# A change to a kernel

A Trainium2 kernel in Tile. Each change is traced through the code before it is run; then its result is given, and at the end why.

## The inputs

From the reference program:

~~~python
D_MODEL = 1024
BATCH = 1
SEQ = 512
DEPTH = 2
N_MEM = 256
XA_HEADS = 4
XA_HD = D_MODEL // XA_HEADS
W_A = D_MODEL
H_A = 8
HD_A = W_A // H_A
CONV_A = 4
C_RG = 8.0
W_B = D_MODEL // 2
POOL_WINDOWS = (2, 4, 8, 16)
G_B = len(POOL_WINDOWS)
HD_B = W_B // G_B
IN_AB = 2 * W_A + W_B
OUT_AB = W_A + W_B
CONV_C = 31
D_FF = 3 * D_MODEL
CONV_F = 3
EPS = 1e-6
N_EVEN = (DEPTH + 1) // 2
N_ODD = DEPTH // 2
kernel_name = "hybrid_rglru_pool_conformer_xattn_convffn"
~~~

The reference program's inputs, by name, type and shape:

~~~text
x: float32 [1, 512, 1024]
mem: float32 [1, 256, 1024]
ab_norm: float32 [1, 1024]
ab_w_in: float32 [1, 1024, 2560]
a_conv_w: float32 [1, 4, 1024]
a_conv_b: float32 [1, 1024]
a_gate_x_w: float32 [1, 8, 128, 128]
a_gate_x_b: float32 [1, 1024]
a_gate_a_w: float32 [1, 8, 128, 128]
a_gate_a_b: float32 [1, 1024]
a_lambda: float32 [1, 1024]
b_group_w: float32 [1, 4, 128, 128]
b_group_b: float32 [1, 512]
b_scale: float32 [1, 512]
ab_w_out: float32 [1, 1536, 1024]
c_norm: float32 [1, 1024]
c_w_pw1: float32 [1, 1024, 2048]
c_b_pw1: float32 [1, 2048]
c_dw_w: float32 [1, 31, 1024]
c_dw_b: float32 [1, 1024]
c_ln_g: float32 [1, 1024]
c_ln_b: float32 [1, 1024]
c_w_pw2: float32 [1, 1024, 1024]
c_b_pw2: float32 [1, 1024]
xa_norm: float32 [2, 1024]
xa_mem_norm: float32 [2, 1024]
xa_wq: float32 [2, 1024, 1024]
xa_wk: float32 [2, 1024, 1024]
xa_wv: float32 [2, 1024, 1024]
xa_wo: float32 [2, 1024, 1024]
f_norm: float32 [2, 1024]
f_w_up: float32 [2, 1024, 6144]
f_dw_w: float32 [2, 3, 3072]
f_dw_b: float32 [2, 3072]
f_w_down: float32 [2, 3072, 1024]
final_norm: float32 [1024]
~~~

## The kernel

This version passes the check below. Parts that the changes do not touch are left out, as marked.

~~~python
from contextlib import ExitStack
import numpy as np
import concourse.bass as bass
import concourse.tile as tile
from concourse import mybir
from concourse._compat import with_exitstack
from concourse.masks import make_identity
F32 = mybir.dt.float32
F32R = mybir.dt.float32r
AF = mybir.ActivationFunctionType
ALU = mybir.AluOpType
P = 128
T = 512
TC = 384
D = 1024
C = D // P
M = 256
HEADS = 4
D_FF = 3 * D
CF = D_FF // P
NG = 6
GC = CF // NG
EPS = 1e-6
AHEAD = 100
PAIRED = (0, 4, 1, 5, 2, 6, 3, 7)
ORDERED = {mybir.EngineType.PE, mybir.EngineType.Activation, mybir.EngineType.DVE, mybir.EngineType.Pool}
# ... lines 27 to 41 stand in the diff
_COL = {}
_n = 0
for _name, _w in _PARAMS:
    _COL[_name] = _n
    _n += _w
NPAR = _n
@with_exitstack
def trunk(ctx: ExitStack, tc: tile.TileContext, I: dict, out: list):
    nc = tc.nc
    V, A, G, PE = nc.vector, nc.scalar, nc.gpsimd, nc.tensor
# ... lines 52 to 55 left out
    wp = ctx.enter_context(tc.tile_pool(name="w", bufs=4))
    tmp = ctx.enter_context(tc.tile_pool(name="tmp", bufs=8))
    small = ctx.enter_context(tc.tile_pool(name="small", bufs=8))
    psum = ctx.enter_context(tc.tile_pool(name="ps", bufs=5, space=bass.MemoryType.PSUM))
    stat = ctx.enter_context(tc.tile_pool(name="stat", bufs=1, space=bass.MemoryType.PSUM))
    aux = ctx.enter_context(tc.tile_pool(name="aux", bufs=2, space=bass.MemoryType.PSUM))
    uid, fetched = [0], [None, None]
    def nm(s):
        uid[0] += 1
        return f"{s}_{uid[0]}"
    def act_r():
        return act.tile([P, T], F32R, tag="act", name=nm("act"))
    def act_f():
        return act.tile([P, T], F32, tag="act", name=nm("actf"))
# ... lines 70 to 73 left out
    def tmp_f(n=T):
        return tmp.tile([P, n], F32, tag="tmp", name=nm("tmp"))
    def main_ps():
        return psum.tile([P, T], F32, tag="mm", name=nm("mm"))
    def aux_ps():
        return aux.tile([P, T], F32, tag="aux", name=nm("aux"))
    wide = [True, 0]
    def mm_ps():
        wide[1] += 1
        return aux_ps() if wide[0] and wide[1] % 7 in (2, 5) else main_ps()
    def stat_ps():
        return stat.tile([P, T], F32, tag="stat", name=nm("stat"))
    eps = cpool.tile([P, 1], F32, tag="eps", name="eps")
    G.memset(eps, EPS)
    A.activation(small.tile([P, 1], F32, tag="warm", name="warm", bufs=1), eps, AF.Copy)
    par = cpool.tile([P, NPAR], F32, tag="par", name="par")
    A.dma_start(par[:, : 3 * C], I["params"][:, : 3 * C])
    xall = xpool.tile([P, C, T], F32, tag="x", name="x")
    X = [xall[:, c] for c in range(C)]
    def col(name, i=0):
        j = _COL[name] + i
        return par[:, j : j + 1]
    onesf = cpool.tile([P, P], F32, tag="onesf", name="onesf")
    G.memset(onesf, 1.0 / D)
    fourth = cpool.tile([P, P], F32, tag="fourth", name="fourth")
    G.memset(fourth, 1.0 / 32)
    unit = cpool.tile([P, P], F32, tag="unit", name="unit")
    G.memset(unit, 1.0)
    ones = cpool.tile([P, P], F32R, tag="ones", name="ones")
    V.tensor_copy(ones, onesf)
    idle = stat_ps()
    for _ in range(10):
# ... lines 106 to 109 left out
    for t in range(16):
        G.memset(invt[:, t : t + 1], 1.0 / (t + 1))
    def load_w(src=None, eng=None, raw=None, parts=1, ahead=AHEAD, park=False):
        with tc.high_priority(ahead):
            if raw is None:
                raw = wp.tile([P, D], F32, tag="raw", name=nm("raw"), bufs=3)
                fetched[0] = nc.sync.dma_start(raw, src)
            if park:
                both = [split(raw[:, i : i + T], None, None, eng) for i in (0, T)]
                return [b[0] for b in both], [b[1] for b in both]
            hi = wp.tile([P, D], F32R, tag="whi", name=nm("whi"))
            lo = wp.tile([P, D], F32R, tag="wlo", name=nm("wlo"))
            n = D // parts
            for i in range(0, D, n):
                split(raw[:, i : i + n], hi[:, i : i + n], lo[:, i : i + n], eng)
        return hi, lo
    def split(src, hi=None, lo=None, eng=None):
        hi = act_r() if hi is None else hi
        lo = act_r() if lo is None else lo
        A.activation(hi, src, AF.Copy)
        fetched[1] = (eng or V).tensor_tensor(lo, src, hi.bitcast(F32), op=ALU.subtract)
        return hi, lo
    def add(out, a, b):
        V.tensor_tensor(out, a, b, op=ALU.add)
# ... lines 134 to 140 left out
        V.tensor_tensor(lo, src, hi.bitcast(F32), op=ALU.subtract)
        return hi, lo
    def mm3(ps, w, x, first, last):
        (wh, wl), (xh, xl) = w, x
        PE.matmul(ps, wh, xh, start=first, stop=False)
        PE.matmul(ps, wh, xl, start=False, stop=False)
        PE.matmul(ps, wl, xh, start=False, stop=last)
# ... lines 148 to 157 left out
    def blk(w, i, n=P):
        hi, lo = (w.hi, w.lo) if isinstance(w, Piece) else w
        if isinstance(hi, list):
            hi, lo, i = hi[i // T], lo[i // T], i % T
        return hi[:, i : i + n], lo[:, i : i + n]
    class Norm:
        due = None
        def __init__(self, gain):
            self.gain, self.x, self.ss, self.n = gain, [None] * C, None, 0
        def feed(self, c):
            g = col(self.gain[0], self.gain[1] + c)
            hi, lo = act_r(), act_r()
            A.activation(hi, X[c], AF.Copy, scale=g)
            self.last = V.scalar_tensor_tensor(lo, X[c], g, hi.bitcast(F32), op0=ALU.mult, op1=ALU.subtract)
            self.x[c] = (hi, lo)
            sq = tmp_f()
            A.activation(sq, X[c], AF.Square)
            if self.ss is None:
                self.ss = sq
            else:
                new = tmp_f()
                V.tensor_tensor(new, self.ss, sq, op=ALU.add)
                self.ss = new
# ... lines 181 to 183 left out
    class Scaled:
        def __init__(self, gain):
            self.gain, self.x, self.ss, self.copied = gain, [None] * C, None, []
        def feed(self, c):
            sq = tmp_f()
            self.square = A.activation(sq, X[c], AF.Square).ins
            if self.ss is not None:
                V.tensor_tensor(sq, self.ss, sq, op=ALU.add)
            self.ss = sq
        def scale(self):
            self.sums()
            self.spread()
        def sums(self):
            self.d = token_scale(self.ss, onesf)
        def spread(self):
            self.r = aux_ps()
            PE.matmul(self.r, unit, self.d, start=True, stop=True)
        def split(self, c):
            self.scaled(c)
            self.high(c)
            self.low(c)
        def scaled(self, c):
            self.x[c] = act_f()
            V.scalar_tensor_tensor(
                self.x[c], X[c], col(self.gain[0], self.gain[1] + c), self.r, op0=ALU.mult, op1=ALU.mult
            )
        def high(self, c):
            hi = act_r()
            self.copied.append(A.activation(hi, self.x[c], AF.Copy).ins)
            self.x[c] = self.x[c], hi
        def low(self, c):
            self.x[c] = low(*self.x[c])
    def mean_all(s, n=T):
        return mean_of(split(s, act_r()[:, :n], act_r()[:, :n]), n)
    def mean_of(parts, n=T):
        hi, lo = parts
        ps = stat_ps()
        PE.matmul(ps[:, :n], ones, hi, start=True, stop=False)
        PE.matmul(ps[:, :n], ones, lo, start=False, stop=True)
        return ps
    def rstd(s, n=T, keep=False):
        return scale_of(mean_all(s, n), n, keep)
    def quarters(ps, xs):
        def quarter(j):
            n = len(xs) - 4 + j
            return PE.matmul(ps[32 * j : 32 * j + 32], onesf[:, :32], xs[n], start=n < 4, stop=n >= 4)
        with tc.issue_after(quarter(3).ins):
            for j in range(3):
                quarter(j)
    def total(ps, out):
        f = tmp_f()
        A.activation(f, ps, AF.Copy)
        PE.matmul(out, fourth, f, start=True, stop=True)
        return out
    def scale_of(ps, n=T, keep=False):
        sd = tmp_f(n)
        A.activation(sd, ps[:, :n], AF.Sqrt, bias=eps)
        r = small.tile([P, n], F32, tag="rs" if keep else "r", name=nm("r"), bufs=1)
        V.reciprocal(r, sd)
        return r
    def token_sums(s, weight):
        ps = stat_ps()
# ... lines 246 to 248 left out
    def token_scale(s, weight):
        ps = token_sums(s, weight)
        rt = small.tile([P, 4], F32, tag="rtok", name=nm("rtok"), bufs=2)
        A.activation(rt, ps[:, :4], AF.Sqrt, bias=eps)
        V.reciprocal(rt, rt)
        d = tmp_f()
# ... lines 255 to 259 left out
    def project(w, i, xs):
        ps = mm_ps()
        for k in range(C):
            mm3(ps, blk(w, k * P), xs[k], k == 0, k == C - 1)
        if Norm.due:
            Norm.due.r = rstd(Norm.due.ss)
            Norm.due = None
        return ps
    def project_all(ws, xs):
        ps = [mm_ps() for _ in ws]
        for k in range(C):
            for w, p in zip(ws, ps):
                mm3(p, blk(w, k * P), xs[k], k == 0, k == C - 1)
        return ps
    class Memory:
        r = rt = None
        def __init__(self, layer, eng=None, load=True):
            self.layer, self.eng = layer, eng
            self.m = [big_f(), big_f()]
            self.xs = [None, None]
            if load:
                for h in range(2):
                    nc.sync.dma_start(self.m[h], I["mem"][h])
        def operand(self, h, js=range(4)):
            hi, lo = self.xs[h] = self.xs[h] or (big_r(), big_r())
            for j in js:
                at = slice(j * M, (j + 1) * M)
                g = col("xa_mem_norm", self.layer * C + h * 4 + j)
                A.activation(hi[:, at], self.m[h][:, at], AF.Copy, scale=g)
                V.scalar_tensor_tensor(
                    lo[:, at], self.m[h][:, at], g, hi[:, at].bitcast(F32), op0=ALU.mult, op1=ALU.subtract
                )
        def outputs(self):
            self.k = [(big_r(), big_r()) for _ in range(2)]
            self.v = [(big_r(), big_r()) for _ in range(2)]
        def squares(self):
# ... lines 296 to 298 left out
            yield
# ... lines 300 to 302 left out
            yield
        def scales(self):
            ps = stat_ps()
# ... lines 306 to 308 left out
            A.activation(Memory.rt, ps[:, :2], AF.Sqrt, bias=eps)
            V.reciprocal(Memory.rt, Memory.rt)
            self.d = tmp_f(M)
# ... lines 312 to 315 left out
        def spread(self):
            ps = stat_ps()
            PE.matmul(ps[:, :M], unit, self.d, start=True, stop=True)
            Memory.r = small.tile([P, M], F32, tag="rs", name="rs", bufs=1)
            A.activation(Memory.r, ps[:, :M], AF.Copy)
        def chunk(self, c, at=0, n=M):
            return blk(self.xs[c // 4], (c % 4) * M + at, n)
        def key_piece(self, n, **how):
            w = load_w(I["wk"][self.layer * C + n], self.eng, **how)
            Memory.fetched = fetched[0]
            return w
        def keys(self, n, w=None):
            ps = self.products(w or self.key_piece(n))
            split(ps[:, :M], *self.key(n))
        def key(self, n):
            return blk(self.k[n // 4], (n % 4) * M, M)
        def products(self, w, ps=None, ks=range(C)):
# ... lines 333 to 336 left out
        def piece(self, i, **how):
            w = load_w(I["wv"][self.layer * C + i], self.eng, **how)
            Memory.fetched = fetched[0]
            return w
        def sums(self, nh, ps, ready=()):
            for kp in range(4):
                w = ready[kp] if kp < len(ready) else self.piece(nh * 4 + kp)
                for i in range(2):
                    k = 2 * kp + i
                    xs = [self.chunk(k, kc * P, P) for kc in range(2)]
                    hi, lo = blk(w, i * T, T)
                    for j, x in ((0, hi), (1, hi), (0, lo)):
                        for p, m in zip(ps, xs):
                            PE.matmul(p, m[j], x, start=k == 0 and j == 0 and x is hi, stop=k == C - 1 and x is lo)
                    yield
        def scaled(self, nh, ps):
            for kc in range(2):
                hi, _ = blk(self.v[kc], nh * T, T)
# ... lines 355 to 359 left out
    def attention(layer, norm, mem, nxt, six):
        q, o, es, ps, acc = [None] * C, [None] * C, {}, {}, {}
        rq = small.tile([P, 8], F32, tag="rq", name=nm("rq"), bufs=1)
        def query(n, w):
            ps = mm_ps()
            for i, k in enumerate(PAIRED):
                mm3(ps, blk(w, k * P), norm.x[k], i == 0, i == C - 1)
            return ps
        def token_norm():
            t = token_sums(norm.ss, onesf)
            A.activation(rq[:, :4], t[:, :4], AF.Sqrt, bias=eps)
# ... lines 371 to 374 left out
        def score(h, half):
            ps = aux_ps()
            for j in range(2):
                qc = 2 * half + j
# ... lines 379 to 385 left out
            e = tmp_f()
# ... lines 387 to 391 left out
            V.tensor_tensor(mx, mx, rq[:, 2 * half : 2 * half + 2], op=ALU.mult)
            yield
            sm = small.tile([P, 2], F32, tag="sm", name=nm("sm"))
            for j in range(2):
                qc = 4 + 2 * half + j
                A.activation(
                    e[:, j * M : (j + 1) * M], e[:, j * M : (j + 1) * M], AF.Exp,
                    bias=mx[:, j : j + 1], scale=rq[:, qc : qc + 1], accum_out=sm[:, j : j + 1],
                )
            yield
# ... lines 402 to 404 left out
            es.setdefault(h, []).append(e)
            yield
        def scores(h):
            for half in range(2):
                for _ in score(h, half):
                    pass
        def transpose(h):
            ps[h] = [aux_ps(), aux_ps()]
            for kc, pt in enumerate(ps[h]):
# ... lines 414 to 416 left out
        def turned(h):
            hs = [high(pt) for pt in ps[h]]
            ps[h] = [low(*x) for x in zip(ps[h], hs)]
        def mix(h):
            outs = []
            for d in range(2):
                outs.append(mm_ps())
                for kc in range(2):
                    mm3(outs[d], blk(mem.v[kc], (2 * h + d) * P), ps[h][kc], kc == 0, kc == 1)
            return outs
        def mixed(h):
            for d, out in enumerate(mix(h)):
                o[2 * h + d] = split(out)
        def back(n, ks):
            if n not in acc:
                acc[n] = mm_ps(), wo.get(n) or load_w(I["wo"][layer * C + n])
# ... lines 433 to 438 left out
        with tc.high_priority(AHEAD):
            w = [Piece(I["wq"][layer * 2 + n]) for n in range(2)]
# ... lines 441 to 443 left out
            pairs = [Blocks(I["wfour"][layer * 3 + i], [0]) for i in range(3)]
# ... lines 445 to 452 left out
        def begin(i, name):
            if i < 3:
                pairs[i].high(name)
            elif name != "s3":
                n = 0 if name == "a11" else 4
                wo[n] = Piece(I["wo"][layer * C + n])
                wo[n].high()
        def end(i, name):
            if i < 3:
                pairs[i].low(name)
            elif name != "s3":
                wo[0 if name == "a11" else 4].low()
        def unit(i, before):
# ... lines 466 to 468 left out
            f, g, u, v = tmp_f(), tmp_f(), tmp_f(), tmp_f()
# ... lines 470 to 473 left out
            for _ in before:
# ... lines 475 to 477 left out
            if i:
# ... lines 479 to 482 left out
                for k in range(2):
                    o[2 * i - 2 + k] = split(out[k])
# ... lines 485 to 537 left out
        with tc.manual_schedule(engines=ORDERED):
            first = query(0, w[0])
# ... lines 540 to 581 left out
    class Seven:
        B11, B21, B22, T1, T2, T3, T4 = range(7)
        def __init__(self, norm, n=4):
# ... lines 585 to 589 left out
        def sums(self, k):
# ... lines 591 to 600 left out
            at = slice(k * M, (k + 1) * M)
# ... lines 602 to 609 left out
        def product(self, ps, w, j, first=True):
# ... lines 611 to 619 left out
    class Blocks:
# ... lines 621 to 630 left out
        def high(self, name):
# ... lines 632 to 641 left out
            at = {"a11": slice(0, T), "a12": slice(T, D)}.get(name)
            if at:
                self.w[name] = self.hi[:, at], self.lo[:, at]
# ... lines 645 to 648 left out
        def block(self, name):
            return getattr(self, {"a12": "a12", "a22": "a22", "s1": "z"}.get(name, "r"))
        def low(self, name):
            hi, lo = self.w[name]
            V.tensor_tensor(lo, self.block(name), hi.bitcast(F32), op=ALU.subtract)
            if name == "a11":
                G.dma_start(self.r, self.z, accum_op=ALU.add)
            elif name == "a22" and not self.ring:
                G.dma_start(self.z, self.a22, accum_op=ALU.add)
            elif name == "s3":
                G.dma_start(self.r, self.a22, accum_op=ALU.add)
                if self.ring:
                    G.dma_start(self.z, self.a22, accum_op=ALU.add)
            elif name == "s2":
                G.dma_start(self.r, self.a12, accum_op=ALU.add)
    def ffn(layer, norm, nxt, seven):
        ys = {}
        class Down:
            def __init__(self, g, j):
                self.g, self.j = g, j
            def load(self):
                self.w = Piece(I["wdown"][(layer * NG + self.g) * (C // 2) + self.j], big_f())
# ... lines 671 to 679 left out
        pairs = {c: Blocks(I["wpair"][layer * (CF - GC) + c - GC]) for c in range(GC, CF)}
# ... lines 681 to 687 left out
        def gating(c, f, g, ps, u3):
            y = tmp_f()
            dw = lambda j: col("f_dw_w", (layer * 3 + j) * CF + c)
            V.tensor_tensor(g, g, norm.r, op=ALU.mult)
            A.activation(y, g, AF.Identity, scale=dw(2), bias=col("f_dw_b", layer * CF + c))
            yield
            add(f[:, :M], ps, u3)
            V.tensor_tensor(f, f, norm.r, op=ALU.mult)
            for s in (1, 2):
                V.scalar_tensor_tensor(y[:, s:], g[:, : T - s], dw(2 - s), y[:, s:], op0=ALU.mult, op1=ALU.add)
            yield
            A.activation(y, y, AF.Gelu_apprx_tanh)
            yield
# ... lines 701 to 703 left out
            yield
            V.tensor_tensor(ys[c][1], y, ys[c][0].bitcast(F32), op=ALU.subtract)
        def unit(c):
# ... lines 707 to 709 left out
            f, g, u, v = tmp_f(), tmp_f(), tmp_f(), tmp_f()
# ... lines 711 to 734 left out
            if c in downs:
                due = downs[c].out(0, aux_ps())
# ... lines 737 to 761 left out
            if c in downs:
                due = downs[c].out(1, aux_ps())
        def opening():
            nonlocal left, due
            norm.r, ps, y = None, {}, [None] * GC
            def start(i):
                ps[i] = main_ps()
                x = w.pop(0)
                for k in range(C):
                    mm3(ps[i], blk(x, k * P), norm.x[k], k == 0, k == C - 1)
            def fetch(i):
                w.append(Piece(I["wup"][(layer * 2 + i % 2) * GC + i // 2]))
                w[-1].high()
            def gate(c):
                g = tmp_f()
                V.tensor_tensor(g, ps.pop(2 * c), norm.r, op=ALU.mult)
                y[c] = tmp_f()
                dw = lambda j: col("f_dw_w", (layer * 3 + j) * CF + c)
                A.activation(y[c], g, AF.Identity, scale=dw(2), bias=col("f_dw_b", layer * CF + c))
                yield
                for s in (1, 2):
                    V.scalar_tensor_tensor(
                        y[c][:, s:], g[:, : T - s], dw(2 - s), y[c][:, s:], op0=ALU.mult, op1=ALU.add
                    )
                yield
                A.activation(y[c], y[c], AF.Gelu_apprx_tanh)
                yield
                V.tensor_tensor(y[c], y[c], norm.r, op=ALU.mult)
            def values(c):
                V.tensor_tensor(y[c], ps.pop(2 * c + 1), y[c], op=ALU.mult)
# ... lines 792 to 795 left out
            ss = split(norm.ss)
# ... lines 797 to 799 left out
            for name in ("a11", "a22", "a12"):
                high(first, name)
                low(first, name)
            norm.r = scale_of(mean_of(ss))
# ... lines 804 to 807 left out
            g = gate(0)
            next(g)
            high(first, "s3")
            high(first, "s1")
            next(g)
            low(first, "s3")
            next(g)
            low(first, "s1")
# ... lines 816 to 824 left out
            g = gate(1)
            next(g)
            high(first, "s2")
            next(g)
            low(first, "s2")
# ... lines 830 to 842 left out
            g = gate(2)
# ... lines 844 to 850 left out
            downs[first].load()
# ... lines 852 to 855 left out
            downs[first].w.high()
            g = gate(3)
# ... lines 858 to 860 left out
            downs[first].w.low()
# ... lines 862 to 865 left out
            def rest():
                values(3)
                yield
# ... lines 869 to 871 left out
        first, second = GC, GC + 1
        with tc.high_priority(AHEAD):
            w = [Piece(I["wup"][(layer * 2 + k) * GC]) for k in range(2)]
# ... lines 875 to 877 left out
        with tc.issue_after(Memory.fetched.ins):
            pairs[first].load()
            pairs[first].load_second()
        with tc.manual_schedule(engines=ORDERED):
            opening()
            for c in range(GC, CF):
                unit(c)
            due()
            for _ in left:
                pass
        if nxt:
            mem = Memory(1)
            mem.operand(0)
# ... lines 891 to 897 stand in the diff
            for j in range(C // 2):
                for i in range(2):
                    downs[CF + j].out(i, mm_ps())()
            return mem, parked
        else:
            finish([ys[(NG - 1) * GC + k] for k in range(GC)], downs[CF].w)
    def finish(y, w):
        w = [w] + [load_w(I["wdown"][(2 * NG - 1) * (C // 2) + j]) for j in range(1, C // 2)]
        gains = big_f()
        nc.sync.dma_start(gains, I["final_norm"])
        ss, st, xt = None, stat_ps(), big_f()
        for n in range(C):
# ... lines 910 to 913 left out
            if n % 4 == 1:
                at, h = aux_ps(), n // 4
                for i in range(4):
                    PE.transpose(at[:, i * P : (i + 1) * P], X[4 * h + i][:, TC:], ident)
                A.activation(xt[:, h * T : (h + 1) * T], at, AF.Copy)
            V.tensor_tensor(x, x, ps, op=ALU.add)
            sq = tmp_f(TC)
# ... lines 921 to 923 left out
            if 0 < n < C - 1:
                V.tensor_tensor(sq, sq, ss, op=ALU.add)
            if n < C - 1:
                ss = sq
        sm = small.tile([P, 5], F32, tag="smt", name="smt", bufs=1)
        H = T // 2
        def last(j):
            at = slice(j * H, (j + 1) * H)
# ... lines 932 to 934 left out
            V.tensor_tensor(xt[:, at], xt[:, at], ps, op=ALU.add)
            f = tmp_f(H)
            A.activation(f, xt[:, at], AF.Square, accum_out=sm[:, j : j + 1])
            (V if j == 3 else G).tensor_tensor(xt[:, at], xt[:, at], gains[:, at], op=ALU.mult)
            if j:
                V.tensor_tensor(sm[:, j : j + 1], sm[:, j - 1 : j], sm[:, j : j + 1], op=ALU.add)
        last(0)
        n_b = TC // P
        for j in range(n_b):
            for s, first in ((ss, True), (sq, False)):
                PE.matmul(st[:, j : j + 1], s[:, j * P : (j + 1) * P], onesf[:, :1], start=first, stop=not first)
        rt = small.tile([P, 4], F32, tag="rtok", name=nm("rtok"), bufs=2)
        A.activation(rt[:, :n_b], st[:, :n_b], AF.Sqrt, bias=eps)
        V.reciprocal(rt[:, :n_b], rt[:, :n_b])
        d = tmp_f(TC)
# ... lines 950 to 953 left out
        last(1)
        r = aux_ps()[:, :TC]
        PE.matmul(r, unit, d, start=True, stop=True)
        rs = tmp_f(TC)
        A.activation(rs, r, AF.Copy)
        for n in range(C):
            x, g = X[n][:, :TC], col("final_norm", n)
            if n in (1, 4):
                A.activation(x, x, AF.Copy, scale=g)
                G.tensor_tensor(x, x, rs, op=ALU.mult)
# ... lines 964 to 968 left out
            if n == 2:
                last(2)
            elif n == 5:
                last(3)
        A.activation(sm[:, 4:], sm[:, 3:4], AF.Sqrt, bias=eps, scale=1.0 / D)
# ... lines 974 to 978 left out
    def mixer(norm, nxt):
        gw = {}
        h_of, y = [None] * C, [None] * (C + 4)
        def load_in(kind, c):
            at = {"gate": 0, "rec": C, "pool": 2 * C}[kind]
            return load_w(I["win"][at + c])
        def rec(c, xr):
            ps = project(load_in("rec", c), c, norm.x)
            A.activation(xr, ps, AF.Identity, scale=col("a_conv_w", 3 * C + c), bias=col("a_conv_b", c))
            for s in (1, 2, 3):
                V.scalar_tensor_tensor(
                    xr[:, s:], ps[:, : T - s], col("a_conv_w", (3 - s) * C + c), xr[:, s:], op0=ALU.mult, op1=ALU.add
                )
            return split(xr)
        def gates(b, xr, xs):
            if b % 2 == 0:
                gw[b // 2] = load_w(I["wgates"][b // 2])
            ga, gx, a = big_f(), big_f(), big_f()
            for i in range(2):
                c = 2 * b + i
                for g, at, k in ((ga, T, C), (gx, 0, 0)):
                    ps = mm_ps()
                    mm3(ps, blk(gw[b // 2], at + c % 4 * P), xs[i], True, True)
                    A.activation(g[:, i * T : (i + 1) * T], ps, AF.Tanh, bias=hb[:, k + c : k + c + 1], scale=0.5)
            V.scalar_tensor_tensor(gx, gx, 1.0, xr, op0=ALU.add, op1=ALU.mult)
            for i in range(2):
                at, c = slice(i * T, (i + 1) * T), 2 * b + i
                l, n = lc[:, c : c + 1], ln[:, c : c + 1]
                A.activation(a[:, at], ga[:, at], AF.Exp, scale=l, bias=l)
                A.activation(ga[:, at], ga[:, at], AF.Tanh, scale=n, bias=n)
            for i in range(2):
                at = slice(i * T, (i + 1) * T)
                sq = tmp_f()
                A.activation(sq, a[:, at], AF.Square)
                V.scalar_tensor_tensor(ga[:, at], sq, 1.0, ga[:, at], op0=ALU.add, op1=ALU.mult)
            A.activation(ga, ga, AF.Sqrt, scale=0.25)
            V.tensor_tensor(gx, gx, ga, op=ALU.mult)
            for i in range(2):
                at = slice(i * T, (i + 1) * T)
                V.tensor_tensor_scan(gx[:, at], a[:, at], gx[:, at], 0.0, op0=ALU.mult, op1=ALU.add)
                h_of[2 * b + i] = gx[:, at]
        def gate_branch(c):
            ps = project(load_in("gate", c), c, norm.x)
            y[c] = tmp_f()
            A.activation(y[c], ps, AF.Gelu_apprx_tanh)
        def gated(c):
            G.tensor_tensor(y[c], y[c], h_of[c], op=ALU.mult)
            y[c] = split(y[c])
        pooled = [None] * 4
        def pool(g):
            w = WINDOWS[g]
            ps = project(load_in("pool", g), g, norm.x)
            z = tmp_f(T + 16)
            G.memset(z[:, :16], 0.0)
            A.activation(z[:, 16:], ps, AF.Copy)
            s, step = z, 1
            while step < w:
                new = tmp_f(T + 16)
                at = 2 * step - 1
                G.tensor_tensor(new[:, at:], s[:, at:], s[:, at - step : T + 16 - step], op=ALU.add)
                s, step = new, 2 * step
            return g, w, s, ps
        def pool_end(g, w, s, ps):
            p = tmp_f()
# ... lines 1043 to 1045 left out
            pooled[g] = split(p)
        def pool_map(g):
            ps = mm_ps()
            mm3(ps, blk(wg, g * P), pooled[g], True, True)
            f = tmp_f()
            V.tensor_scalar(f, ps, col("b_group_b", g), col("b_scale", g), op0=ALU.add, op1=ALU.mult)
            y[C + g] = split(f)
        def recs(b):
            xr = big_f()
            xs = [rec(2 * b + i, xr[:, i * T : (i + 1) * T]) for i in range(2)]
            return b, xr, xs
        r0 = recs(0)
        behind = fetched[1].ins
# ... lines 1059 to 1062 left out
        with tc.issue_after(behind):
# ... lines 1064 to 1082 left out
            at = _COL["a_gate_x_b"]
            V.tensor_scalar(hb, par[:, at : at + 2 * C], 0.5, None, op0=ALU.mult)
# ... lines 1085 to 1092 left out
        gated(1)
# ... lines 1094 to 1098 left out
        wg = load_w(I["wpool"])
        pool_map(0)
        gated(3)
        pool_map(1)
        gate_branch(4)
        gated(0)
        pool_end(*pool(3))
        gates(*r3)
        gated(4)
        gated(2)
        gate_branch(5)
        gated(5)
# ... lines 1111 to 1114 left out
        gated(6)
        gated(7)
        for j in range(C // 2):
            ps = [mm_ps(), mm_ps()]
            for kg in range(3):
                w = load_w(I["wout"][j * 3 + kg])
# ... lines 1121 to 1125 left out
                n = j + 4 * i
                V.tensor_tensor(X[n], X[n], ps[i], op=ALU.add)
                nxt.feed(n)
            if j == 0:
                six = Seven(nxt, 3)
            if j < 3:
                for _ in six.sums(j):
                    pass
        wide[0] = False
        return six
# ... lines 1136 to 1162 stand in the diff
            n = 4 * PE_GROUPS[c]
            taps[c] = big_f()[:, : n * 32].rearrange("p (a b) -> p a b", b=32)
            first = _COL["c_dw_pe"] + c * 32
            w = par[:, first : first + n]
            G.tensor_tensor(
                taps[c], fold.unsqueeze(1).broadcast_to([P, n, 32]), w.unsqueeze(2).broadcast_to([P, n, 32]), op=ALU.mult
            )
        def conv_pe(c):
            accs[c] = aux_ps()
            def tile(g, j):
                s = 4 * g
                return PE.matmul(
                    accs[c][32 * j : 32 * j + 32, s:], taps[c][:, 4 * g + j], hs[c][1][j][:, : T - s],
                    start=s == 0, stop=g == PE_GROUPS[c] - 1,
                )
            with tc.issue_after(tile(0, 3).ins):
                for g in range(PE_GROUPS[c]):
# ... lines 1180 to 1226 stand in the diff
                norm.high(c)
                if c + 1 < C:
# ... lines 1229 to 1276 stand in the diff
                    next(steps, None)
            go(2)
            quarters(mu, outs)
            f = tmp_f()
            A.activation(f, mu, AF.Copy)
            ready.append(mem.piece(6))
            go(1)
            mean, var, sqs = aux_ps(), aux_ps(), []
            PE.matmul(mean, fourth, f, start=True, stop=True)
            for c in range(C):
                V.tensor_tensor(outs[c], outs[c], mean, op=ALU.subtract)
                sqs.append(tmp_f())
                A.activation(sqs[c], outs[c], AF.Square)
                if c == 3:
                    go(3)
                    quarters(var, sqs)
            A.activation(small.tile([P, 1], F32, tag="warm", name="root2", bufs=1), sqs[7][:, :1], AF.Sqrt)
            ready.append(mem.piece(7))
            go(1)
            quarters(var, sqs)
            f = tmp_f()
            A.activation(f, var, AF.Copy)
            go(1)
            root = stat_ps()
            for j in range(4):
                PE.matmul(root[:, j : j + 1], f[:, j * P : (j + 1) * P], fourth[:, :1], start=True, stop=True)
            rt = small.tile([P, 4], F32, tag="rtok", name=nm("rtok"), bufs=2)
            A.activation(rt, root[:, :4], AF.Sqrt, bias=eps)
            A.activation(small.tile([P, 1], F32, tag="warm", name="silu", bufs=1), eps, AF.Silu)
            V.reciprocal(rt, rt)
            d = tmp_f()
            V.tensor_tensor(
                d.rearrange("p (a b) -> p a b", a=4), ident.unsqueeze(1).broadcast_to([P, 4, P]),
# ... lines 1310 to 1312 left out
            steps = mem.sums(1, ps[1], ready[4:])
            go(2)
            r = aux_ps()
            PE.matmul(r, unit, d, start=True, stop=True)
            go(8)
            def scaled(c):
                if c < C:
                    V.tensor_tensor(outs[c], outs[c], r, op=ALU.mult)
            def silu(c):
                if c < C:
                    A.activation(outs[c], outs[c], AF.Silu, scale=col("c_ln_g", c), bias=col("c_ln_b", c))
            def halves(raw):
                return [(raw[:, i : i + T], high(raw[:, i : i + T])) for i in (0, T)]
            def lows(parts):
                return [list(x) for x in zip(*[low(*b) for b in parts])]
            raws = []
            for n in range(2):
                raws.append(wp.tile([P, D], F32, tag="raw", name=nm("raw"), bufs=3))
                nc.sync.dma_start(raws[n], I["pw2"][PAIRED[n]])
# ... lines 1332 to 1336 left out
            for c in range(C):
                hi = high(outs[c])
                scaled(c + 3)
                xs[c] = low(outs[c], hi)
# ... lines 1341 to 1343 left out
                if c == 0:
                    pw.append(lows(parts))
                elif c == 1:
                    pw.append(load_w(I["pw2"][PAIRED[2]]))
                elif c == 5:
                    mem.scaled(1, ps[1])
            mem.eng = None
        wide[0] = True
        def finish(n, ps):
            V.scalar_tensor_tensor(X[n], ps, col("c_b_pw2", n), X[n], op0=ALU.add, op1=ALU.add)
            nxt.feed(n)
        six = Seven(nxt, 3)
        for n, ps in zip(PAIRED, project_all(pw, xs)):
            finish(n, ps)
        for n in PAIRED[3:]:
            if n == 5:
                for _ in six.sums(0):
                    pass
            finish(n, project(load_w(I["pw2"][n]), n, xs))
            if n in (5, 6):
                for _ in six.sums(n - 4):
# ... lines 1365 to 1368 left out
    mem = Memory(0, load=False)
    m = mem.m
    with tc.manual_schedule(engines=ORDERED | {mybir.EngineType.SP}):
        raws, ready = [], []
        def fetch(n, at=slice(0, D)):
            if n == len(raws):
                raws.append(wp.tile([P, D], F32, tag="raw", name=nm("raw"), bufs=3))
            nc.sync.dma_start(raws[n][:, at], I["wv"][n][:, at])
        def half(n, i):
            if n == len(ready):
                ready.append(tuple(wp.tile([P, D], F32R, tag=t, name=nm(t)) for t in ("whi", "wlo")))
            split(*[x[:, i * T : (i + 1) * T] for x in (raws[n], *ready[n])])
        for i in range(2):
            nc.sync.dma_start(m[0][:, i * M : (i + 1) * M], I["mem"][0][:, i * M : (i + 1) * M])
            fetch(0, slice(i * T, (i + 1) * T))
        nc.sync.dma_start(m[0][:, T:], I["mem"][0][:, T:])
        for i in range(2):
            fetch(1, slice(i * T, (i + 1) * T))
        nc.sync.dma_start(m[1], I["mem"][1])
        fetch(2)
        ps = [[mm_ps(), mm_ps()] for _ in range(2)]
        steps = mem.sums(0, ps[0], ready)
        for k in range(C):
            mem.operand(k // 4, [k % 4])
            half(k // 2, k % 2)
# ... lines 1394 to 1396 left out
            if k == 3:
                nc.sync.dma_start(X[0], I["x"][0])
            elif k == 5:
                for c in (1, 2):
                    nc.sync.dma_start(X[c], I["x"][c])
        next(steps, None)
        late = [load_w(raw=raws[4])]
# ... lines 1404 to 1406 left out
        for c in (3, 4, 5):
            nc.sync.dma_start(X[c], I["x"][c])
        mem.outputs()
        steps = mem.sums(1, ps[1], late)
        late.append(load_w(raw=raws[5]))
        next(sq)
        for _ in range(4):
            next(steps)
        late.append(load_w(raw=raws[6]))
        mem.scales()
        late.append(load_w(raw=raws[7]))
        w = [Piece(I["wk"][0])]
        w[0].high()
        next(steps)
        mem.spread()
        w[0].low()
        for c in (6, 7):
            nc.sync.dma_start(X[c], I["x"][c])
# ... lines 1425 to 1428 left out
        w.append(Piece(I["wk"][1]))
        w[1].high()
        w[1].low()
        nc.sync.dma_start(par[:, 3 * C :], I["params"][:, 3 * C :])
# ... lines 1433 to 1438 left out
        for n, cs in enumerate(((), (), (), (0, 1), (2,), (3, 4), (5, 6), (7,))):
            now = mem.products(w[n], ks=range(4))
            if n == 3:
                n0.spread()
# ... lines 1443 to 1445 left out
            if n + 2 < C:
                w.append(Piece(I["wk"][n + 2]))
# ... lines 1448 to 1467 left out
        split(held[:, :M], *mem.key(n))
# ... lines 1469 to 1473 left out
    mem, parked = ffn(0, n2, n3, attention(0, n1, mem, n2, six))
    six = conformer(n3, n4, mem, parked)
    ffn(1, n5, None, attention(1, n4, mem, n5, six))
def _cols(w):
    k, n = w.shape
    return w.reshape(k // P, P, n // P, P).transpose(2, 1, 0, 3).reshape(n // P, P, k)
def _pairs(w, rows):
    k, n = w.shape
    g = k // (rows * P)
    return w.reshape(g, rows, P, n // (2 * P), 2 * P).transpose(0, 3, 2, 1, 4).reshape(g, n // (2 * P), P, rows * 2 * P)
def _fours(g, v):
    return np.concatenate([g[:, :, :T], v[:, :, :T], v[:, :, T:], g[:, :, T:]], axis=2)
def _layout(inputs):
# ... lines 1487 to 1493 stand in the diff
    wout = a["ab_w_out"][0]
    wout = np.concatenate([wout[: D // 2], wout[D:], wout[D // 2 : D]], axis=0)
    wv = a["xa_wv"].reshape(2, 4, 2, P, 2, T).transpose(0, 4, 1, 3, 2, 5).reshape(2 * C, P, D)
    up = a["f_w_up"]
    return {
        "x": a["x"][0].T.reshape(C, P, T),
        "mem": a["mem"][0].T.reshape(2, 4, P, M).transpose(0, 2, 1, 3).reshape(2, P, 4 * M),
        "params": np.concatenate(params, axis=1),
        "win": _cols(a["ab_w_in"][0]),
# ... lines 1503 to 1510 left out
        "pw1": _cols(a["c_w_pw1"][0]),
# ... lines 1512 to 1517 left out
        "wup": np.concatenate([_cols(w[:, at : at + GC * P]) for w in up for at in (0, CF * P)]),
# ... lines 1519 to 1522 left out
def kernel(**inputs):
# ... lines 1524 to 1531 left out
    shapes = {"out": (C, P, TC), "last": (T - TC, D)}
# ... lines 1533 to 1537 left out
    return np.concatenate([r["out"].reshape(D, TC).T, r["last"].reshape(T - TC, D)], axis=0).reshape(1, T, D)
~~~

## The check

Each version is built for the chip and then run in the instruction-level simulator with its race detector on. The run must end, and the outputs must be finite and agree with the reference within bounds. A version can fail by a data race, a semaphore race, a deadlock, NaN or inf, wrong values, a read of memory that it has not written, or a refusal by the build. The simulator fills memory that was never written with NaN and refuses most reads of bytes that still belong to an earlier tile. Tile gives a tile its slot at its first write; tiles of one tag take their slots in the order in which the code first writes them, while other ready work may be reordered; a deadlock over slots is found when the kernel is built. The race detector takes semaphore waits and drains, with what follows from them, as order. Queue order serves between TensorE's matmuls and transposes, except in the row-tile case below; on another engine it does not order a compute instruction's write after an earlier compute instruction's read, whatever the distance. It also counts as data races, when nothing orders them, two engines on one PSUM bank and 32-partition quadrant, reads included; two matmuls from different row tiles of one tiling mode into one bank and quadrant; and two Pool instructions in which different Q7 cores both read or both write the same 16 partitions, the cores being counted from each operand's start partition. A wait on an engine's compute instruction covers its earlier compute instructions. Most reads of SBUF or PSUM bytes last written under another tensor's name are refused, padding included.

## Change 1, to the kernel above

~~~diff
--- before.py
+++ after.py
@@ -27,15 +27,15 @@
 URGENT = 600
 C_RG = 8.0
 TAPS = 31
-PE_GROUPS = [2, 2, 2, 2, 2, 2, 2, 8]
-N_POOL = [5] * 7 + [0]
-LAG = 5
-KE = 4
+PE_GROUPS = [0, 0, 4, 0, 4, 0, 2, 6]
+N_POOL = 5
+KE = 3
+PARKED = 4
 WINDOWS = (2, 4, 8, 16)
 _PARAMS = [
     ("xa_mem_norm", 2 * C), ("ab_norm", C), ("a_conv_w", 4 * C), ("a_conv_b", C), ("a_gate_x_b", C), ("a_gate_a_b", C),
     ("a_lambda", C), ("b_group_b", 4), ("b_scale", 4), ("c_norm", C), ("c_b_pw1", 2 * C),
-    ("c_dw_w", (TAPS - 4 * min(PE_GROUPS)) * C), ("c_dw_b", C), ("c_ln_g", C), ("c_ln_b", C), ("c_b_pw2", C),
+    ("c_dw_w", TAPS * C), ("c_dw_b", C), ("c_ln_g", C), ("c_ln_b", C), ("c_b_pw2", C),
     ("xa_norm", 2 * C), ("f_norm", 2 * C), ("f_dw_w", 6 * CF),
     ("f_dw_b", 2 * CF), ("final_norm", C), ("c_dw_pe", 32 * C),
 ]
@@ -891,7 +891,7 @@
             mem.operand(1)
             mem.outputs()
             parked = []
-            for n in range(KE):
+            for n in range(PARKED):
                 if n + 1 < C // 2:
                     downs[CF + n + 1].w = load_w(I["wdown"][(layer * NG + NG - 1) * (C // 2) + n + 1])
                 parked.append(mem.key_piece(n, park=True))
@@ -1136,27 +1136,25 @@
     def conformer(norm, nxt, mem, parked):
         fold = small.tile([P, 32], F32, tag="fold", name="fold", bufs=1)
         V.tensor_reduce(fold, ident.rearrange("p (a b) -> p a b", b=4), axis=mybir.AxisListType.X, op=ALU.add)
-        hs, outs, sig = [None] * C, [], [None]
-        def gate(c, psb):
-            b = tmp_f()
-            sig[0] = A.activation(b, psb, AF.Sigmoid, bias=col("c_b_pw1", C + c))
-            return b
-        def pieces(c):
-            return load_w(I["pw1"][C + c], V if c == 2 else G), load_w(I["pw1"][c], G)
-        def glu(c, w):
-            b = gate(c, project(w[0], c, norm.x))
-            gated(c, b, project(w[1], c, norm.x))
-        def gated(c, b, psa, queues=(nc.sync,)):
+        hs, outs = [None] * C, []
+        b, psa = [None] * C, [None] * C
+        def sigmoid(c, psb):
+            b[c] = tmp_f()
+            A.activation(b[c], psb, AF.Sigmoid, bias=col("c_b_pw1", C + c))
+        def gated(c):
             h = tmp.tile([P, T + 4], F32, tag="h", name=nm("h"), bufs=4)
-            G.memset(h[:, :4], 0.0)
-            V.scalar_tensor_tensor(h[:, 4:], psa, col("c_b_pw1", c), b, op0=ALU.add, op1=ALU.mult)
-            stacked = [act_f() for _ in range(4)]
-            for j in range(4):
+            if PE_GROUPS[c]:
+                G.memset(h[:, :4], 0.0)
+            V.scalar_tensor_tensor(h[:, 4:], psa[c], col("c_b_pw1", c), b[c], op0=ALU.add, op1=ALU.mult)
+            stacked = []
+            for j in range(4 if PE_GROUPS[c] else 0):
+                stacked.append(act_f())
                 v = h[32 * j : 32 * j + 32, 1 : 1 + T].unsqueeze(1).broadcast_to([32, 4, T])
                 dims = [list(d) for d in v.ap]
                 dims[1][0] = 1
-                queues[j % len(queues)].dma_start(stacked[j], bass.AP(v.tensor, v.offset, dims))
+                nc.sync.dma_start(stacked[j], bass.AP(v.tensor, v.offset, dims))
             hs[c] = h[:, 4:], stacked
+            aside[c] = set_aside(c)
         def tap(s, c):
             return col("c_dw_w", (TAPS - 1 - s) * C + c)
         def spread(c):
@@ -1180,47 +1178,55 @@
                     for j in range(3 if g == 0 else 4):
                         last = tile(g, j)
             return last
-        def conv(c):
-            h, ps = hs[c][0], accs[c]
-            z = act_f()
+        def shifts(c):
             first = 4 * PE_GROUPS[c]
-            for s in range(first, first + N_POOL[c]):
-                if s == first:
-                    G.memset(z[:, :s], 0.0)
+            return list(range(first, first + N_POOL)), list(range(first + N_POOL, TAPS))
+        def set_aside(c):
+            h, (pool, _) = hs[c][0], shifts(c)
+            z = zs[c] = act_f()
+            for s in pool:
+                if s == pool[0]:
+                    if s:
+                        G.memset(z[:, :s], 0.0)
                     A.activation(z[:, s:], h[:, : T - s], AF.Copy, scale=tap(s, c))
                 else:
                     f = tmp_f()
                     A.activation(f[:, s:], h[:, : T - s], AF.Copy, scale=tap(s, c))
                     G.tensor_tensor(z[:, s:], z[:, s:], f[:, s:], op=ALU.add)
-            for i, s in enumerate(range(first + N_POOL[c], TAPS)):
-                V.scalar_tensor_tensor(ps[:, s:], h[:, : T - s], tap(s, c), ps[:, s:], op0=ALU.mult, op1=ALU.add)
-                if i == LAG and pend:
-                    merge(*pend.pop())
-            if pend:
-                merge(*pend.pop())
-            pend.append((c, z, ps))
-        def merge(c, z, ps):
-            if N_POOL[c]:
-                V.scalar_tensor_tensor(z, ps, col("c_dw_b", c), z, op0=ALU.add, op1=ALU.add)
-            else:
-                A.activation(z, ps, AF.Identity, bias=col("c_dw_b", c))
-            outs.append(z)
-            if c % 4 == 3:
-                quarters(mu, outs)
-        pend, taps = [], [None] * C
-        accs = [None] * C
-        w = [load_w(I["pw1"][n]) for n in (C, 0, C + 1, 1)]
+                yield
+        def conv(c):
+            h, (pool, own) = hs[c][0], shifts(c)
+            if not pool[0]:
+                accs[c] = aux_ps()
+                pool[0], own[0] = own[0], pool[0]
+            ps = accs[c]
+            for s in own:
+                if s:
+                    V.scalar_tensor_tensor(ps[:, s:], h[:, : T - s], tap(s, c), ps[:, s:], op0=ALU.mult, op1=ALU.add)
+                else:
+                    V.tensor_scalar(ps, h, tap(s, c), None, op0=ALU.mult)
+                yield
+        def merge(c):
+            V.scalar_tensor_tensor(zs[c], accs[c], col("c_dw_b", c), zs[c], op0=ALU.add, op1=ALU.add)
+            outs.append(zs[c])
         def warm(name, func, ins):
             with tc.issue_after(ins):
                 A.activation(small.tile([P, 1], F32, tag="warm", name=name, bufs=1), eps, func)
+        taps, accs, zs, aside, convs = [[None] * C for _ in range(5)]
+        names = [k + str(c) for c in range(C) for k in "GV"] + ["K%d" % n for n in range(PARKED, C)]
+        ws = {}
+        def weights(eng=None):
+            k, n = names[len(ws)][0], int(names[len(ws)][1:])
+            ws[names[len(ws)]] = mem.key_piece(n) if k == "K" else load_w(I["pw1"][n + (C if k == "G" else 0)], eng)
+        for _ in range(4):
+            weights()
         warm("token", AF.Sqrt, norm.square)
-        for n in range(KE - 1):
+        for n in range(KE):
             mem.keys(n, parked[n])
             if n == 1:
                 with tc.high_priority(URGENT):
                     norm.scale()
-        spread(0)
-        spread(1)
+        spread(2)
         with tc.high_priority(URGENT), tc.manual_schedule(engines={mybir.EngineType.Activation, mybir.EngineType.DVE}):
             norm.scaled(0)
             for c in range(C):
@@ -1229,48 +1235,52 @@
                     norm.scaled(c + 1)
                 norm.low(c)
         warm("gates", AF.Sigmoid, norm.copied[3])
-        ps = project_all(w[:2], norm.x)
-        with tc.high_priority(URGENT):
-            gated(0, gate(0, ps[0]), ps[1], (nc.sync, A))
-        with tc.issue_after(sig[0].ins):
-            pair = pieces(2)
-        ps = project(w[2], 1, norm.x)
-        with tc.high_priority(URGENT):
-            b = gate(1, ps)
-        mu = stat_ps()
-        conv_pe(0)
-        gated(1, b, project(w[3], 1, norm.x))
-        w = pair
-        for c in range(C - 1):
-            if c:
-                conv_pe(c)
-            if c < C - 2:
-                spread(c + 2)
-            conv(c)
-            if c < C - 2:
-                glu(c + 2, w)
-                if c < C - 3:
-                    w = pieces(c + 3)
-            if c == 1:
-                mem.keys(KE - 1, parked[KE - 1])
-            elif c in (3, 4):
-                mem.keys(KE + c - 3)
         xs = [None] * C
+        mem.eng = G
         with tc.manual_schedule(engines=ORDERED):
-            w = [mem.key_piece(n) for n in (KE + 2, KE + 3)]
-            mem.eng = G
-            ready = [mem.piece(i, park=True) for i in range(3)]
-            for n in range(2):
-                mem.keys(KE + 2 + n, w[n])
-            ready.append(mem.piece(3, park=True))
-            last = conv_pe(C - 1)
+            ps0 = project_all([ws["G0"], ws["V0"]], norm.x)
+            mu = stat_ps()
+            def run(script):
+                for step in script.split():
+                    k, c, n = step[0], int(step[1]), int(step[2:] or 0)
+                    if k == "G":
+                        sigmoid(c, project(ws[step], c, norm.x))
+                    elif k == "V":
+                        psa[c] = project(ws[step], c, norm.x)
+                    elif k == "S":
+                        gated(c)
+                    elif k == "T":
+                        convs[c] = convs[c] or conv(c)
+                        for _ in range(n):
+                            next(convs[c])
+                    elif k == "P":
+                        for _ in range(n):
+                            next(aside[c])
+                    elif k == "M":
+                        assert next(convs[c], True) and next(aside[c], True)
+                        merge(c)
+                    elif k == "F":
+                        weights(G)
+                    elif k == "C":
+                        conv_pe(c)
+                    elif k == "W":
+                        spread(c)
+                    elif k == "K":
+                        mem.keys(c, ws.get(step, parked[c] if c < PARKED else None))
+                    elif k == "Q":
+                        quarters(mu, outs)
+            sigmoid(0, ps0[0])
+            psa[0] = ps0[1]
+            run("S0 G1 F0 P02 F0 P03 T015 V1 F0 S1 T011 P12 F0 G2 P13 F0 T15 M0 V2 S2 W4 F0 P22 G3 F0 P23")
+            run("T114 V3 S3 T17 F0 C2 P32 G4 F0 P33 T25 M1 T25 T34 V4 S4 F0 P42 T31 M2 G5 F0 P43 W6 T313 V5 S5 F0 P52")
+            run("T38 C4 T45 M3 T45 G6 F0 P53 T53 V6 S6 F0 P62 T52 M4 Q0 K3 G7 F0 P63 W7 T516 V7 S7 F0 P72 T55 C6")
+            run("T63 K4 P73 T62 M5 K5")
+            ready = [mem.piece(i) for i in range(2)]
+            run("T65 K6 T64 K7 C7 T64 M6 T72 M7")
+            ready += [mem.piece(i, park=True) for i in (2, 3)]
             ps = [[mm_ps(), mm_ps()] for _ in range(2)]
-            z = act_f()
-            A.activation(z, accs[C - 1], AF.Identity, bias=col("c_dw_b", C - 1))
-            merge(*pend.pop())
-            outs.append(z)
             mem.eng = None
-            ready += [mem.piece(i) for i in (4, 5)]
+            ready += [mem.piece(i, park=True) for i in (4, 5)]
             steps = mem.sums(0, ps[0], ready)
             def go(n):
                 for _ in range(n):
@@ -1487,7 +1497,7 @@
     a = {k: np.asarray(v) for k, v in inputs.items()}
     params = []
     w = np.concatenate([np.zeros((1, D), np.float32), a["c_dw_w"][0]])[::-1].reshape(8, 4, C, 4, 32)[:, ::-1]
-    a["c_dw_w"] = a["c_dw_w"][:, : TAPS - 4 * min(PE_GROUPS)]
+    a["c_dw_w"] = a["c_dw_w"][:, :TAPS]
     a["c_dw_pe"] = w.transpose(2, 0, 3, 4, 1)
     for name, width in _PARAMS:
         params.append(a[name].reshape(width, P).T)
~~~

### Trace

1. The hunks in order.
   - Constants: `PE_GROUPS = [0, 0, 4, 0, 4, 0, 2, 6]`, `N_POOL = 5`, `KE = 3`, `PARKED = 4`. `c_dw_w` widens from 23*8 to 31*8 columns of `par`, so `par` grows by 256 bytes.
   - `ffn`: the parking loop runs over `PARKED`, still 4.
   - `conformer`: `gated` now skips `stacked` for zero groups and creates a generator `set_aside(c)`. It touches tags `h`, `act` and `tmp`.
   - `conv` becomes a generator, which takes its own `aux` bank for zero groups. `merge` is simplified, and `shifts` is new.
   - A script now drives everything under `manual_schedule`: tags `whi`/`wlo`, `aux`, `mm`, and the `stat` tile `mu`.
   - `ready` is now parked for pieces 2 to 5 and plain for 0, 1.
   - `_layout`: the slice becomes `[:, :TAPS]`.

2. Parameters. `tap(s, c)` reads `(30 - s) * C + c`. For s = 0 that is 240 + c, inside the 248 columns. `a["c_dw_w"][:, :31]` reshapes to `(248, P)`. Shapes agree.

3. Do the assertions at `M` hold? The counts parse as `step[1]` for c and `step[2:]` for n.
   - For c = 0, 1, 3, 5 `own` has 31 - 5 = 26 entries. Scripted: 15+11, 5+14+7, 4+1+13+8, 3+2+16+5. All are 26.
   - For c = 2, 4 `first` is 16 and `own` has 10: 5+5 each.
   - For c = 6 `first` is 8 and `own` has 18: 3+2+5+4+4.
   - For c = 7 `first` is 24 and `own` has 2: `T72`.
   - Every `P` pair is 2+3 = 5.
   
   At `M` both generators stand past their last item, so `next(..., True)` gives True and no assertion fires.

4. Do weights run out of slots? `names` has 16 G/V entries and K4 to K7, 20 in all. Four come before the script and it holds 16 `F0`. With four `whi` slots, the fifth load (G2) needs G0, already used by `project_all`; V2 needs V0, also used. A middle trip, G6, follows `G4`. The last, K7, needs V7 and comes after `V7`. Pieces 0 and 1 follow `K4` and `K5`. No weight waits for a later use.

5. Slots of `h` (4) and `aux` (2). `S4` needs h0, released before `M0`; `S5` follows `M1`, `S6` follows `M2`, `S7` follows `M3`. For `aux`: accs 0 and 1 coexist; `C2` follows `M0`, `T34` follows `M1`, `C4` follows `M2`, `T53` follows `M3`, `C6` follows `M4`, `C7` follows `M5`. `wide[0]` is False, so `mm_ps` takes no `aux`. `act` depth is set in lines left out, so nothing is claimed on it.

6. Legality. `V.tensor_scalar(ps, h, tap(s, c), None, op0=ALU.mult)` writes fp32 PSUM from SBUF. `G.tensor_tensor(z..., f...)` touches only SBUF, as the Trainium skill's PSUM page requires of GpSimd. The first own tap on a zero-group channel is s = 0 and fills all 512 columns of the bank, so later adds read written data. Those operands are sound.

7. Does each tap appear exactly once? Take c = 0. `shifts(0)` returns `list(range(0, 5)), list(range(5, 31))`, fresh lists at each call. In `conv`, `if not pool[0]` is true, and `pool[0], own[0] = own[0], pool[0]` alters only its local lists: `own` = [0, 6, ..., 30]. `set_aside` calls `shifts(c)` itself, and gets `pool` = [0, 1, 2, 3, 4]. Its first trip has s = 0: no memset, and `A.activation(z[:, s:], ..., scale=tap(s, c))` puts tap 0 into `z`. Then `conv` puts tap 0 into `ps` as well, and `merge` adds both. Tap 0 counts twice and tap 5 nowhere. The same holds for c = 1, 3 and 5. No later line restores it: half the channels carry a wrong convolution.

8. For nonzero groups (c = 2): PE covers shifts 0 to 15, `set_aside` 16 to 20, `conv` 21 to 30. The swap is skipped because `pool[0]` is 16. These channels are complete.

9. Mean sums. `quarters` takes `n = len(xs) - 4 + j` with `start=n < 4`. Before `Q0` the script has run `M0 M1 M2 M3 M4`, so `outs` holds 5. Then n = 1, 2, 3, 4: `outs[0]` is omitted, and j = 3 uses `outs[4]` with `start=False`. The later `quarters(mu, outs)` at length 8 takes 4 to 7, so `outs[4]` is counted twice. The mean is therefore wrong for every channel.

10. What does that `start=False` matmul meet in partitions 96 to 127 of the `stat` bank? The PSUM page says that it overwrites where the bit is clear and adds where it is set. The preceding `stat` tile is the one of `token_sums`, which `token_scale` reads at `ps[:, :4]`; its writing lines are left out. At most its small columns can keep set bits, and there an old tile's value would be added. Whether the simulator counts this as a refused read is not stated, so a refusal is possible and not certain. Elsewhere the bank is overwritten with finite data.

11. Does the doubled tap wash out? `merge` feeds `outs`, which are normalised, pass SiLU and `pw2`, and are added to X. The kernel carries hi/lo pairs through its matmuls, which points to fine agreement, and a replaced tap on 512 of 1024 channels is far above rounding.

12. Weighing. Slots, counts and legality show no build failure in the printed lines. Two faults are certain on every schedule: tap 0 doubled with tap 5 lost, and the mean built from outs 1 to 4 plus 4 to 7. Both give finite wrong numbers. The unstarted accumulate might instead be refused as a stale read. The forecast is wrong values, with a stale read the second candidate.

Verdict before the run: it gives wrong values (chance of passing: 2 in 100).

### Result

The version read memory that it had not written, or went out of bounds.

~~~text
RuntimeError: Attempt to read data for psum tensor stat_1427_7907 (id: 326) accessed memory that's potentially conflicting with
  - stat_1395_7761 (line 85, id: 321)
~~~

## Trying a fix

Steps 9 and 10 found it: `stat_1427_7907` is, by the name count, likely `mu`, and `stat_1395_7761` the earlier tile of `token_sums`; `Q0` after `M4` accumulates unstarted. `Q0` belongs between `M3` and `M4`. Step 7's tap swap is mended inside `shifts`, so both generators see it.

~~~diff
--- before.py
+++ after.py
@@ -1181,5 +1181,8 @@
         def shifts(c):
             first = 4 * PE_GROUPS[c]
-            return list(range(first, first + N_POOL)), list(range(first + N_POOL, TAPS))
+            pool, own = list(range(first, first + N_POOL)), list(range(first + N_POOL, TAPS))
+            if not first:
+                pool[0], own[0] = own[0], pool[0]
+            return pool, own
         def set_aside(c):
             h, (pool, _) = hs[c][0], shifts(c)
@@ -1197,7 +1200,6 @@
         def conv(c):
             h, (pool, own) = hs[c][0], shifts(c)
-            if not pool[0]:
+            if not own[0]:
                 accs[c] = aux_ps()
-                pool[0], own[0] = own[0], pool[0]
             ps = accs[c]
             for s in own:
@@ -1274,5 +1276,5 @@
             run("S0 G1 F0 P02 F0 P03 T015 V1 F0 S1 T011 P12 F0 G2 P13 F0 T15 M0 V2 S2 W4 F0 P22 G3 F0 P23")
             run("T114 V3 S3 T17 F0 C2 P32 G4 F0 P33 T25 M1 T25 T34 V4 S4 F0 P42 T31 M2 G5 F0 P43 W6 T313 V5 S5 F0 P52")
-            run("T38 C4 T45 M3 T45 G6 F0 P53 T53 V6 S6 F0 P62 T52 M4 Q0 K3 G7 F0 P63 W7 T516 V7 S7 F0 P72 T55 C6")
+            run("T38 C4 T45 M3 T45 G6 F0 P53 T53 V6 S6 F0 P62 T52 Q0 M4 K3 G7 F0 P63 W7 T516 V7 S7 F0 P72 T55 C6")
             run("T63 K4 P73 T62 M5 K5")
             ready = [mem.piece(i) for i in range(2)]
~~~

At `Q0` the list now holds four outputs, so all four quadrant matmuls start, and the later call adds 4 to 7. On zero-group channels `z` starts at tap 5 behind a memset of five columns and `ps` at tap 0. List lengths, hence script counts, stay 5 and 26, and no tile is added. The new memset only adds Pool work. The left-out lines and slot timing are the remaining risk, and it is small. Chance of passing: 87 in 100.

The patched version passed the check.

The run passes, so the stale read is gone and the outputs agree with the reference; the patched version was not run on a chip. Moving `Q0` cures the fault and adds no wait of its own; the change is kept. The swap inside `shifts` was not run apart from it, so neither repair is tested alone; no line of the swap touches a `stat` tile, so the stale read is put down to the move of `Q0` alone. The "name count" in the cause rests partly on left-out lines. The later `quarters(mu, outs)` needs no mending, with `outs` at length 8.

## Why change 1 failed

The rule comes from two places. The check refuses "most reads of bytes that still belong to an earlier tile". The Trainium skill's PSUM page says that a matmul without `first_mm` adds wherever the written bit is set, so such a matmul on a reused bank reads what the earlier tile left wherever that tile's bits are still set.

A chip would be harmed too (not run): the code alone leaves out `outs[0]` and counts `outs[4]` twice, and by the PSUM page stale sums are added where bits are set.

In the kernel before the change, `if c % 4 == 3:` in `merge`, right after `outs.append(z)`, made the first call at length 4, and the call after `go(2)` came at length 8.

The trace in hindsight. Steps 9 and 10 reached the fault; the ranking failed. Step 10 says "Whether the simulator counts this as a refused read is not stated". The check states that most reads of bytes that still belong to an earlier tile are refused, and step 10 had itself found that columns of `ps[:, :4]` may keep set bits.

Step 12 then called the refusal only possible and put wrong values first. Those appear when outputs are compared, whereas a refusal stops the run before that. `PE.matmul(..., start=n < 4, ...)` with n = 4, on a reused one-slot `stat` tag, showed this before the run.

The doubled tap 0 and lost tap 5 of step 7 follow from the code, but the failing run stopped before any output was compared, so it does not show them. The patched version does not have them: `shifts` makes the swap and returns the same split to both users. The counts of steps 3, 4 and 8 recount correctly.

To carry over. When a change moves a call that derives its start flags from a list's length, recount that length at the new place. A first matmul left without start on a reused PSUM slot can accumulate onto the earlier tile and be refused before any wrong value is compared.
